# A change to a kernel

A Trainium2 kernel in Tile for eight cores. Each change is traced through the code before it is run; then its result is given, and at the end why.

## The inputs

From the reference program:

~~~python
D_MODEL = 1024
BATCH = 1
SEQ = 1024
DEPTH = 2
N_A_LAYERS = DEPTH // 2
N_B_LAYERS = DEPTH - N_A_LAYERS
RET_HEADS = 4
RET_QK_DIM = D_MODEL // RET_HEADS
RET_V_DIM = 2 * RET_QK_DIM
RET_CHUNK = 128
DIFF_HEAD_DIM = 64
DIFF_HEADS = D_MODEL // (2 * DIFF_HEAD_DIM)
Q_BLOCK = 128
D_FF = ((8 * D_MODEL // 3 + 127) // 128) * 128
CONV_WIDTH = 3
ROPE_BASE = 10000.0
EPS = 1e-6
kernel_name = "yoco_retention_diffattn_convffn"
_drawn_inputs = setup_float32
def setup_float32(seed: int = 0) -> dict:
    key = jax.random.key(0)
    ks = jax.random.split(key, 24)
    D, F = D_MODEL, D_FF
    ret_in = 2 * RET_HEADS * RET_QK_DIM + 2 * RET_HEADS * RET_V_DIM
    ret_v = RET_HEADS * RET_V_DIM
    diff_w = DIFF_HEADS * 2 * DIFF_HEAD_DIM
    def w(k, shape, fan_in):
        return jax.random.normal(k, shape, jnp.float32) * (fan_in ** -0.5)
    def gain(k, shape):
        return 1.0 + 0.02 * jax.random.normal(k, shape, jnp.float32)
    return {
        "x": jax.random.normal(ks[0], (BATCH, SEQ, D), jnp.float32),
        "a_norm_pre": gain(ks[1], (N_A_LAYERS, D)),
        "a_norm_post": gain(ks[2], (N_A_LAYERS, D)),
        "a_w_in": w(ks[3], (N_A_LAYERS, D, ret_in), D),
        "a_w_out": w(ks[4], (N_A_LAYERS, ret_v, D), ret_v),
        "kv_norm": gain(ks[5], (D,)),
        "w_kv": w(ks[6], (D, 2 * diff_w), D),
        "b_norm_pre": gain(ks[7], (N_B_LAYERS, D)),
        "b_norm_post": gain(ks[8], (N_B_LAYERS, D)),
        "b_w_q": w(ks[9], (N_B_LAYERS, D, diff_w), D),
        "b_lambda": 0.1 * jax.random.normal(ks[10], (N_B_LAYERS, 4, DIFF_HEAD_DIM), jnp.float32),
        "b_subln": gain(ks[11], (N_B_LAYERS, 2 * DIFF_HEAD_DIM)),
        "b_w_out": w(ks[12], (N_B_LAYERS, diff_w, D), diff_w),
        "ffn_norm_pre": gain(ks[13], (DEPTH, D)),
        "ffn_norm_post": gain(ks[14], (DEPTH, D)),
        "ffn_w_up": w(ks[15], (DEPTH, D, 2 * F), D),
        "ffn_conv_w": w(ks[16], (DEPTH, CONV_WIDTH, 2 * F), CONV_WIDTH),
        "ffn_conv_b": 0.02 * jax.random.normal(ks[17], (DEPTH, 2 * F), jnp.float32),
        "ffn_w_down": w(ks[18], (DEPTH, F, D), F),
    }
def setup_float32(seed=0):
    import zlib
    import numpy as np
    out = dict(_drawn_inputs(seed))
    spreads = {}
    factors = {'kv_norm': 3.107,
     'b_norm_pre': 4.824,
     'b_norm_post': 17.367,
     'b_subln': 13.553,
     'ffn_norm_post': 3.043}
    for name, (base, spread) in spreads.items():
        noise = np.random.default_rng([zlib.crc32(name.encode()), seed]).standard_normal(out[name].shape)
        drawn = base * np.exp(spread * noise) if base else spread * noise
        out[name] = __import__('jax').numpy.asarray(drawn.astype(out[name].dtype))
    for name, factor in factors.items():
        out[name] = (out[name] * factor).astype(out[name].dtype)
    return out
def setup_inputs():
    return {k: jnp.asarray(v).astype(jnp.bfloat16) for k, v in setup_float32(0).items()}
~~~

## The kernel

This version passes the check below. Parts that the changes do not touch are left out, as marked.

~~~python
import math
import numpy as np
from concourse import bass, mybir
BF = mybir.dt.bfloat16
H16 = mybir.dt.float16
F32 = mybir.dt.float32
I32 = mybir.dt.int32
ET = mybir.EngineType
AF = mybir.ActivationFunctionType
OP = mybir.AluOpType
AX = mybir.AxisListType
GROUPS = [list(range(8))]
D = 1024
S = 1024
C = 512
FF = 2816
FL = 352
EPS = 1e-6
FT = [(0, 128), (128, 128), (256, 96)]
def input_shard_spec():
    all8 = ("core_a", "core_b", "hbm")
    return {
        "a_w_out": (None, all8, None),
        "b_w_q": (None, None, all8),
        "b_w_out": (None, all8, None),
        "ffn_w_down": (None, all8, None),
    }
def _f16(a):
    return np.ascontiguousarray(a.astype(np.float16))
def _bf16(a):
    import ml_dtypes
    return np.ascontiguousarray(a.astype(ml_dtypes.bfloat16))
# ... lines 33 to 42 left out
def _rope_tables():
    half = 128
    inv = 1.0 / (10000.0 ** np.linspace(0.0, 1.0, half))
    ang = inv[:, None] * np.arange(S)[None, :]
    return _f16(np.stack([np.cos(ang), np.sin(ang)], axis=1))
class Plan:
    HOP = 120.0
    def __init__(self):
        self.t = {"pe": 0.0, "act": 0.0, "dve": 0.0}
        self.w = {}
        self.last = {}
    @staticmethod
    def span(ap):
        row = ap.ap[0][0]
        es = mybir.dt.size(ap.dtype)
        lo = ap.offset % row if row else ap.offset
        hi = lo + sum((n - 1) * abs(st) for st, n in list(ap.ap)[1:]) + 1
        return ap.tensor.name, lo * es, hi * es
    def rdy(self, ap):
        name, lo, hi = self.span(ap)
        return max([e for a, b, e, _ in self.w.get(name, ()) if a < hi and lo < b], default=0.0)
    def put(self, ap, end, eng=None):
        name, lo, hi = self.span(ap)
        self.w[name] = [x for x in self.w.get(name, ()) if x[0] < lo or x[1] > hi] + [(lo, hi, end, eng)]
    def op(self, eng, out, ins, dur):
        start = max([self.t[eng]] + [self.rdy(a) for a in ins])
        for a in ins + [out]:
            self.last[a.tensor.name] = max(self.last.get(a.tensor.name, 0.0), start + dur)
        start = max(start, self.rdy(out) - self.HOP)
        self.t[eng] = start + dur
        self.put(out, start + dur + self.HOP, eng)
def _n(ap):
    n = 1
    for d in ap.shape[1:]:
        n *= d
    return n
class Eng:
    def __init__(self, plan, eng, real):
        self.plan, self.eng, self.real = plan, eng, real
# ... lines 82 to 111 left out
def kernel(tc, ins, outs):
# ... lines 113 to 120 left out
    plan = Plan()
    T, A, V = Eng(plan, "pe", nc.tensor), Eng(plan, "act", nc.scalar), Eng(plan, "dve", nc.vector)
    lam_init = 0.8 - 0.6 * math.exp(-0.3)
    with (
# ... lines 125 to 130 left out
        tc.psum_pool(name="ps", bufs=4) as PS,
        tc.psum_pool(name="sc", bufs=2) as SC,
        tc.manual_schedule(engines={ET.PE, ET.Activation, ET.DVE, ET.SP}),
    ):
        pid = nc.sync.partition_id()
        slots1, slots2 = [None] * 4, [None] * 2
        def turn(tile, slots):
            old = slots.pop(0)
            slots.append(tile.tensor.name)
            if old is not None:
                plan.put(tile[:], plan.last.get(old, 0.0) + Plan.HOP)
            return tile
        def ps(shape=(128, 512), dt=F32):
            return turn(PS.tile(list(shape), dt, name="pst", tag="pst"), slots1)
        def ps2(shape=(128, 2, 512), dt=F32):
            return turn(SC.tile(list(shape), dt, name="sct", tag="sct"), slots2)
        xin = K1.tile([128, 1024], BF, name="xin", tag="act")
        for c in range(2):
            nc.sync.dma_start(out=xin[c * 64:(c + 1) * 64, :], in_=ins["x"][0, bass.ds(pid * 64 + c * C, 64), :])
        csth = W.tile([128, 2, 128], H16, name="csth")
        nc.scalar.dma_start(out=csth[:], in_=csth_d[:, :, :])
        cst = W.tile([128, 3, 128], BF, name="cst")
        nc.scalar.dma_start(out=cst[:], in_=cst_d[:, :, :])
        identb = cst[:, 0, :]
        ident = csth[:, 0, :]
        onesb = cst[:, 2, :]
        mneg = cst[:, 1, :]
        gains = W.tile([74, 128], BF, name="gains")
        gnames = [("a_norm_pre", 0), ("a_norm_post", 0), ("kv_norm", None), ("b_norm_pre", 0), ("b_norm_post", 0),
# ... lines 160 to 169 left out
        win = W.tile([128, 8, 1024], BF, name="win", tag="win")
# ... lines 171 to 174 left out
        rope = W.tile([128, 2, 1024], H16, name="rope", tag="rope")
# ... lines 176 to 178 left out
        dec = W.tile([128, 1024], H16, name="dec")
        nc.sync.dma_start(out=dec[:], in_=dec_d[bass.ds(pid, 1), :, :].rearrange("a p f -> (a p) f"))
        wao = W.tile([128, 2, 1024], BF, name="wao")
        nc.sync.dma_start(out=wao[:], in_=ins["a_w_out"][0].rearrange("(t p) f -> p t f", p=128))
        cwr = W.tile([16, FL], BF, name="cwr")
# ... lines 184 to 188 left out
        wup = [W.tile([128, 8, 2, FL], BF, name="wup0"), None]
        wdn = [W.tile([128, 3, 1024], BF, name=f"wdn{l}") for l in range(2)]
        wqkv = W.tile([128, 8, 384], BF, name="wqkv")
        wbo = W.tile([128, 1024], BF, name="wbo")
        lamt = W.tile([128, 4, 64], BF, name="lamt")
        def load_up(l):
            wu = ins["ffn_w_up"][l].rearrange("(t p) f -> p t f", p=128)
            for u in range(2):
                nc.sync.dma_start(out=wup[l][:, :, u, :], in_=wu[:, :, bass.ds(pid * FL + u * FF, FL)])
        def load_down(l):
            wd = ins["ffn_w_down"][l]
            nc.sync.dma_start(out=wdn[l][:, 0:2, :], in_=wd[0:256, :].rearrange("(t p) f -> p t f", p=128))
            nc.sync.dma_start(out=wdn[l][0:96, 2, :], in_=wd[256:352, :])
# ... lines 202 to 210 left out
        def rsqrt(dst, src, p, n, scale):
            pool = K1 if n == 256 else SM
            v = pool.tile([128, n], F32, name="nrv", tag=f"nrv{n}")
            V.tensor_scalar(out=v[:p], in0=src, scalar1=scale, scalar2=EPS, op0=OP.mult, op1=OP.add)
            i1 = pool.tile([128, n], I32, name="nri", tag=f"nri{n}")
            V.tensor_scalar(out=i1[:p], in0=v[:p].bitcast(I32), scalar1=1, scalar2=None, op0=OP.logical_shift_right)
            y = pool.tile([128, n], F32, name="nry", tag=f"nry{n}")
            V.tensor_scalar(out=y[:p].bitcast(I32), in0=i1[:p], scalar1=-1, scalar2=0x5F3759DF, op0=OP.mult, op1=OP.add)
            t = pool.tile([128, n], F32, name="nrt", tag=f"nrt{n}")
            V.tensor_tensor(out=t[:p], in0=y[:p], in1=y[:p], op=OP.mult)
            V.tensor_tensor(out=t[:p], in0=t[:p], in1=v[:p], op=OP.mult)
            q = pool.tile([128, n], F32, name="nrq", tag=f"nrq{n}")
            V.tensor_scalar(out=q[:p], in0=t[:p], scalar1=0.375, scalar2=-1.25, op0=OP.mult, op1=OP.add)
            V.tensor_tensor(out=q[:p], in0=q[:p], in1=t[:p], op=OP.mult)
            V.scalar_tensor_tensor(out=dst, in0=q[:p], scalar=1.875, in1=y[:p], op0=OP.add, op1=OP.mult)
        def evac(dst, src):
            A.copy(out=dst, in_=src)
        sqj = K2.tile([128, 1024], H16, name="sqj", tag="T2")
        ssx = SM.tile([128, 1], F32, name="ssx")
        A.activation(out=sqj[:], in_=xin[:], func=AF.Square, accum_out=ssx[:])
        rx = SM.tile([128, 1], F32, name="rx")
        rsqrt(rx[:], ssx[:], 128, 1, 1.0 / D)
        xn0 = K2.tile([128, 1024], H16, name="xn0", tag="T2")
        V.tensor_scalar(out=xn0[:], in0=xin[:], scalar1=rx[:], scalar2=None, op0=OP.mult)
        gp = ps([128, 80], BF)
        T.transpose(gp[:, 0:74], gains[:, :], identb[0:74, 0:74])
        gT = W.tile([128, 74], F32, name="gT")
        V.tensor_copy(out=gT[:], in_=gp[:, 0:74])
        gTh = W.tile([128, 74], H16, name="gTh")
        V.tensor_copy(out=gTh[:], in_=gT[:])
        def gbc(t, gi):
            return t[:, gi * 8:(gi + 1) * 8].unsqueeze(2).to_broadcast([128, 8, 64])
        xnp = ps2([128, 8, 128], H16)
        for f in range(8):
            T.transpose(xnp[:, f, :], xn0[:, f * 128:(f + 1) * 128], ident)
        xsend = [K1.tile([128, 8, 64], H16, name=f"xsend{c}", tag=("q2", "onT")[c]) for c in range(2)]
        for c in range(2):
            V.tensor_tensor(out=xsend[c][:], in0=xnp[:, :, c * 64:(c + 1) * 64], in1=gbc(gT, 0), op=OP.mult)
        def allgather(dst, src, c):
            with tc.collective(replica_groups=GROUPS, shared_outs=[dst[:]], sems=1, stream=f"s{c}") as cc:
                inc = cc.remote_dma_broadcast_einops(dst[:], src[:], remote_sem=cc.sems[0], repeat="R p f -> S p R f")
                cc.wait_inc(cc.sems[0], inc, acquire=[dst[:]])
            plan.put(dst[:], plan.rdy(src[:]) + 4300)
        def alltoall(dst, src, c):
            with tc.collective(replica_groups=GROUPS, shared_outs=[dst[:]], sems=1, stream=f"s{c}") as cc:
                inc = cc.remote_dma_broadcast_einops(dst[:], src[:], remote_sem=cc.sems[0], rearrange="R p S f -> S p R f")
                cc.wait_inc(cc.sems[0], inc, acquire=[dst[:]])
            plan.put(dst[:], plan.rdy(src[:]) + 4300)
        xT_tiles = {}
        def ag_x(c, src):
            dst = XT.tile([128, 8, 512], H16, name=f"xT{c}", tag=f"xT{c}")
            allgather(dst, src, c)
            xT_tiles[c] = dst
            return dst[:].rearrange("p r (f t) -> p r f t", f=8)
        xa = [ag_x(c, xsend[c][:].rearrange("p f t -> p (f t)")) for c in range(2)]
# ... lines 266 to 268 left out
        xres = [W.tile([128, 8, 64], F32, name=f"xres{c}") for c in range(2)]
        for c in range(2):
            A.copy(out=xres[c][:], in_=xp[:, :, c * 64:(c + 1) * 64])
        def scale_w(wt, gi):
            for t in range(8):
                nc.gpsimd.tensor_scalar(out=wt(t).bitcast(H16), in0=wt(t), scalar1=gT[:, gi * 8 + t:gi * 8 + t + 1], scalar2=None, op0=OP.mult)
        cvT = W.tile([128, 3, 16], F32, name="cvT")
        nlam = W.tile([128, 1], F32, name="nlam")
        subg = W.tile([128, 1], F32, name="subg")
        def setup_late():
            cvp = ps([128, 3, 16], BF)
            for i, (o, n) in enumerate(FT):
                T.transpose(cvp[:n, i, :], cwr[:, o:o + n], identb[0:16, 0:16])
            for i, (o, n) in enumerate(FT):
                V.tensor_copy(out=cvT[:n, i, :], in_=cvp[:n, i, :])
        def setup_lambda():
            lp = SM.tile([128, 2, 64], F32, name="lp")
            lv = lamt[:].rearrange("p (a b) e -> p a b e", b=2)
            V.tensor_tensor(out=lp[:], in0=lv[:, :, 0, :], in1=lv[:, :, 1, :], op=OP.mult)
            ls = SM.tile([128, 2], F32, name="ls")
            V.tensor_reduce(out=ls[:], in_=lp[:], axis=AX.X, op=OP.add)
            le = SM.tile([128, 2], F32, name="le")
# ... lines 291 to 294 left out
        kT = W.tile([128, 2, 1024], H16, name="kT")
        vv = W.tile([128, 8, 256], H16, name="vv")
        MM = 263.0
        def proj_fm(dst_ps, wt, x):
            for f in range(8):
                T.matmul(dst_ps, wt(f), x[:, :, f, :], start=(f == 0), stop=(f == 7))
        def tokens_flat(x):
            xv = K2.tile([128, 8, 512], H16, name="xv", tag="T8")
            for r in range(4):
                V.tensor_copy(out=xv[:, :, r * 128:(r + 1) * 128].rearrange("p f (r t) -> p r f t", r=2),
                                      in_=x[:, 2 * r:2 * r + 2, :, :])
            return xv
        def out_proj(msg, lhs, rhs, ni):
            tiles = {}
            def part(pr, idx):
                if pr not in tiles:
                    tiles[pr] = ps2()
                for u in range(2):
                    for i in idx:
                        T.matmul(tiles[pr][:, u, :], lhs(i, pr * 2 + u), rhs(i), start=(i == 0), stop=(i == ni - 1))
            def out(pr):
                evac(msg[:, :, pr * 2:pr * 2 + 2, :], tiles[pr][:].rearrange("p f (s t) -> p s f t", s=8))
            if ni == 1:
                for pr in range(4):
                    part(pr, [0])
                    yield plan.t["pe"]
                    out(pr)
                return
            for pr in range(2):
                part(pr, range(ni - 1))
                yield plan.t["pe"]
            for pr in range(2):
                part(pr, [ni - 1])
                yield plan.t["pe"]
                out(pr)
            for pr in (2, 3):
                part(pr, range(ni))
                yield plan.t["pe"]
                out(pr)
        def stage_p1(c, x):
            tok = slice(c * C, (c + 1) * C)
            cosb = rope[:, 0:1, tok].to_broadcast([128, 2, 512])
            sinb = rope[:, 1:2, tok].to_broadcast([128, 2, 512])
            qT = K2.tile([128, 2, 512], H16, name="qT", tag="pt0")
            for which in range(2):
                p = ps2()
                for hf in range(2):
                    col = which * 256 + hf * 128
                    proj_fm(p[:, hf, :], lambda f: win[:, f, col:col + 128], x)
                    yield plan.t["pe"]
                raw = K2.tile([128, 2, 512], H16, name="raw")
                A.copy(out=raw[:], in_=p[:])
                ta = K2.tile([128, 2, 512], H16, name="ta")
                tb = K1.tile([128, 2, 512], H16, name="tb")
                V.tensor_tensor(out=ta[:], in0=raw[:], in1=cosb, op=OP.mult)
                V.tensor_tensor(out=tb[:], in0=raw[:], in1=sinb, op=OP.mult)
                dst = [qT[:, 0, :], qT[:, 1, :]] if which == 0 else [kT[:, 0, tok], kT[:, 1, tok]]
                V.tensor_tensor(out=dst[0], in0=ta[:, 0, :], in1=tb[:, 1, :], op=OP.subtract)
                V.tensor_tensor(out=dst[1], in0=tb[:, 0, :], in1=ta[:, 1, :], op=OP.add)
                if which == 0:
                    xv = tokens_flat(x)
            p = ps2([128, 4, 256])
            for m in range(4):
                for f in range(8):
                    T.matmul(p[:, m, :], xv[:, f, m * 128:(m + 1) * 128], win[:, f, 512:768],
                                     start=(f == 0), stop=(f == 7))
                yield plan.t["pe"]
            A.copy(out=vv[:, c * 4:c * 4 + 4, :], in_=p[:])
            gps = ps2()
            sg = K2.tile([128, 2, 512], H16, name="sg")
            for e in range(2):
                proj_fm(gps[:, e, :], lambda f: win[:, f, 768 + e * 128:768 + (e + 1) * 128], x)
                yield plan.t["pe"]
            A.activation(out=sg[:], in_=gps[:], func=AF.Silu)
            sT = K2.tile([128, 8, 512], H16, name="sT", tag="T8")
            njb = 4 * (c + 1)
            for jb in range(njb):
                lo = max(0, jb * 128 - c * C)
                n = C - lo
                off = c * C + lo - jb * 128
                p = ps()
                for dk in range(2):
                    T.matmul(p[:, :n], kT[:, dk, jb * 128:(jb + 1) * 128], qT[:, dk, lo:C],
                                     start=(dk == 0), stop=(dk == 1))
                yield plan.t["pe"]
                V.tensor_tensor(out=sT[:, jb, lo:C], in0=p[:, :n], in1=dec[:, off:off + n], op=OP.mult)
            gat = K1.tile([128, 2, 512], H16, name="gat", tag="act")
            sq = K1.tile([128, 2, 512], BF, name="rsq")
            msg = K2.tile([128, 8, 9, 64], H16, name="msg")
            for e in range(2):
                op_ = ps()
                for jb in range(njb):
                    lo = max(0, jb * 128 - c * C)
                    T.matmul(op_[:, lo:C], vv[:, jb, e * 128:(e + 1) * 128], sT[:, jb, lo:C],
                                     start=(jb == 0), stop=(jb == njb - 1))
                yield plan.t["pe"]
                V.tensor_tensor(out=gat[:, e, :], in0=op_[:], in1=sg[:, e, :], op=OP.mult)
                A.activation(out=sq[:, e, :], in_=op_[:], func=AF.Square)
            yield from out_proj(msg, lambda i, f: wao[:, i, f * 128:(f + 1) * 128], lambda i: gat[:, i, :], 2)
            sp = ps()
            for e in range(2):
                T.matmul(sp[:], onesb, sq[:, e, :], start=(e == 0), stop=(e == 1))
            yield plan.t["pe"]
            evac(msg[:, :, 8, :].bitcast(BF), sp[:].rearrange("p (s t) -> p s t", s=8))
            return msg
        def ex_first(msg, c):
            rcv = RV.tile([128, 8, 576], H16, name=f"rcv{c}", tag=f"rcv{c}")
            alltoall(rcv, msg[:].rearrange("p s f t -> p s (f t)"), c)
            yield plan.rdy(rcv[:])
            rv = rcv[:].rearrange("p (h u) f -> p h u f", u=2)
            hs = K1.tile([128, 4, 8, 64], H16, name="hs", tag="T4")
            hq = K1.tile([128, 4, 64], F32, name="hq", tag="nrq256")
            V.tensor_tensor(out=hq[:], in0=rv[:, :, 0, 512:576].bitcast(BF), in1=rv[:, :, 1, 512:576].bitcast(BF), op=OP.add)
            V.tensor_tensor(out=hs[:].rearrange("p h f t -> p h (f t)"), in0=rv[:, :, 0, 0:512], in1=rv[:, :, 1, 0:512], op=OP.add)
            r4 = K1.tile([128, 256], H16, name="r4")
            rsqrt(r4[:], hq[:].rearrange("p h t -> p (h t)"), 128, 256, 1.0 / 512)
            yield plan.rdy(r4[:])
            r4v = r4[:].rearrange("p (h t) -> p h t", h=4)
            for h in range(4):
                V.tensor_tensor(out=hs[:, h, :, :], in0=hs[:, h, :, :],
                                        in1=r4v[:, h, :].unsqueeze(1).to_broadcast([128, 8, 64]), op=OP.mult)
            h2 = K2.tile([128, 2, 512], H16, name="h2", tag="T2")
            hv = hs[:].rearrange("p h f t -> p h (f t)")
            V.tensor_tensor(out=h2[:], in0=hv[:, 0:2], in1=hv[:, 2:4], op=OP.add)
            y = K1.tile([128, 8, 64], H16, name="ysum")
            V.tensor_tensor(out=y[:].rearrange("p f t -> p (f t)"), in0=h2[:, 0], in1=h2[:, 1], op=OP.add)
            yield plan.rdy(y[:])
            return y
        def ex_sum(msg, c):
            y = K1.tile([128, 8, 64], H16, name="ysum")
# ... lines 425 to 432 left out
        def square(src):
            sq = K1.tile([128, 8, 64], BF, name="esq")
            A.activation(out=sq[:], in_=src, func=AF.Square)
            return sq
        def token_rstd(sq, dt):
            p = ps()
            for f in range(8):
                T.matmul(p[:, 0:64], onesb, sq[:, f, :], start=(f == 0), stop=(f == 7))
            yield plan.rdy(p[:, 0:64])
            r = SM.tile([128, 64], dt, name="trs", tag=f"trs{dt}")
            rsqrt(r[:], p[:, 0:64], 128, 64, 1.0 / D)
            return r[:].unsqueeze(1).to_broadcast([128, 8, 64])
        def post(y, c, gi, last=False):
            sq = square(y[:])
            yg = K2.tile([128, 8, 64], H16, name="yg", tag="yg")
# ... lines 448 to 450 left out
            y2 = K2.tile([128, 8, 64], H16, name="y2", tag="yg")
            V.tensor_tensor(out=y2[:], in0=yg[:], in1=r1, op=OP.mult)
            if last:
                xo = K1.tile([128, 8, 64], BF, name="xo", tag="xn")
                V.tensor_tensor(out=xo[:], in0=xres[c][:], in1=y2[:], op=OP.add)
                yield plan.rdy(xo[:])
                return xo
            V.tensor_tensor(out=xres[c][:], in0=xres[c][:], in1=y2[:], op=OP.add)
            yield plan.rdy(xres[c][:])
            sq = square(xres[c][:])
            yield plan.rdy(sq[:])
            r2 = yield from token_rstd(sq, F32)
            xn = K1.tile([128, 8, 64], H16, name="xn", tag="xn")
            V.tensor_tensor(out=xn[:], in0=xres[c][:], in1=r2, op=OP.mult)
            return xn
        halo = [W.tile([128, 6, 2], H16, name=f"halo{l}") for l in range(2)]
        def stage_f(l, c, x):
            act = K1.tile([128, 3, 512], H16, name="act", tag="act")
            for i, (o, n) in enumerate(FT):
                hb = K2.tile([128, 2, 514], H16, name="hb")
                hc = K2.tile([128, 2, 512], H16, name="hc", tag="raw")
                hv = halo[l][:n, i * 2:i * 2 + 2, :]
                if c == 0:
                    V.memset(hb[:n, :, 0:2], 0.0)
                else:
                    V.tensor_copy(out=hb[:n, :, 0:2], in_=hv)
                for u in range(2):
                    p = ps()
                    for f in range(8):
                        T.matmul(p[:n, :], wup[l][:, f, u, o:o + n].bitcast(H16), x[:, :, f, :], start=(f == 0), stop=(f == 7))
                    yield plan.t["pe"]
                    A.copy(out=hb[:n, u, 2:514], in_=p[:n, :])
                    cv = cvT[:, i, l * 8 + u:l * 8 + 8:2]
                    A.activation(out=hc[:n, u, :], in_=p[:n, :], func=AF.Identity, scale=cv[:n, 2:3], bias=cv[:n, 3:4])
                    t1 = K2.tile([128, 2, 512], H16, name="t1", tag="ta")
                    for j in (1, 0):
                        V.tensor_scalar(out=t1[:n, j, :], in0=hb[:n, u, j:j + 512], scalar1=cv[:n, j:j + 1], scalar2=None, op0=OP.mult)
                    V.tensor_tensor(out=t1[:n, 0, :], in0=t1[:n, 0, :], in1=t1[:n, 1, :], op=OP.add)
                    V.tensor_tensor(out=hc[:n, u, :], in0=hc[:n, u, :], in1=t1[:n, 0, :], op=OP.add)
                if c == 0:
                    V.tensor_copy(out=hv, in_=hb[:n, :, 512:514])
                sg = K2.tile([128, 512], H16, name="sgf", tag="sg")
                A.activation(out=sg[:n], in_=hc[:n, 0, :], func=AF.Silu)
                V.tensor_tensor(out=act[:n, i, :], in0=sg[:n], in1=hc[:n, 1, :], op=OP.mult)
            msg = K2.tile([128, 8, 8, 64], H16, name="msg")
            yield from out_proj(msg, lambda i, f: wdn[l][:FT[i][1], i, f * 128:(f + 1) * 128], lambda i: act[:FT[i][1], i, :], 3)
            return msg
        k2 = {}
        def stage_q(c, x):
            if c == 0:
                k2["t"] = W.tile([128, 2, 1024], H16, name="k2v2", tag="rope")
            k2T = k2["t"][:, 0, :]
            v2 = k2["t"][:, 1, :].rearrange("p (a b) -> p a b", a=8)
            tok = slice(c * C, (c + 1) * C)
            xv = tokens_flat(x)
            p = ps()
            proj_fm(p[:], lambda f: wqkv[:, f, 0:128].bitcast(H16), x)
            q2 = K1.tile([128, 512], H16, name="q2")
            yield plan.t["pe"]
            A.mul(out=q2[:], in_=p[:], mul=0.125)
            p = ps()
            proj_fm(p[:], lambda f: wqkv[:, f, 128:256].bitcast(H16), x)
            yield plan.t["pe"]
            V.tensor_copy(out=k2T[:, tok], in_=p[:])
            p = ps()
            for m in range(4):
                for f in range(8):
                    T.matmul(p[:, m * 128:(m + 1) * 128], xv[:, f, m * 128:(m + 1) * 128], wqkv[:, f, 256:384].bitcast(H16),
                                     start=(f == 0), stop=(f == 7))
            yield plan.t["pe"]
            A.copy(out=v2[:, c * 4:(c + 1) * 4, :], in_=p[:].rearrange("p (a b) -> p a b", a=4))
            osb = K1.tile([128, 4, 128], H16, name="osb", tag="osb")
            oss = SM.tile([128, 4], F32, name="oss")
            def scores(m):
                t = c * 4 + m
                wd = (t + 1) * 128
                pr = []
                lsum = SM.tile([128, 2], F32, name="lsum")
                for u in range(2):
                    sp = ps2([128, 1024])
                    rows = slice(u * 64, (u + 1) * 64)
                    for n0 in range(0, wd, 512):
                        n1 = min(wd, n0 + 512)
                        last = n1 == wd
                        T.matmul(sp[:, n0:n1], q2[rows, m * 128:(m + 1) * 128], k2T[rows, n0:n1], start=True, stop=not last)
                        if last:
                            T.matmul(sp[:, wd - 128:wd], identb, mneg, start=False, stop=True)
                    nm = SM.tile([128, 1], F32, name="nm")
                    V.tensor_reduce(out=nm[:], in_=sp[:, 0:wd], axis=AX.X, op=OP.max, negate=True)
                    pt = K2.tile([128, 1024], H16, name=f"pt{u}")
                    A.activation(out=pt[:, 0:wd], in_=sp[:, 0:wd], func=AF.Exp, bias=nm[:], accum_out=lsum[:, u:u + 1])
                    pr.append(pt)
                rl = SM.tile([128, 2], F32, name="rl")
                V.reciprocal(out=rl[:], in_=lsum[:])
                d0 = K2.tile([128, 128], H16, name="dg0")
                V.tensor_scalar(out=d0[:], in0=ident, scalar1=rl[:, 0:1], scalar2=None, op0=OP.mult)
                d1 = K2.tile([128, 128], H16, name="dg1")
                V.tensor_scalar(out=d1[:], in0=ident, scalar1=rl[:, 1:2], scalar2=nlam[:], op0=OP.mult, op1=OP.mult)
                return pr, d0, d1
            def attend(m, st):
                pr, d0, d1 = st
                t = c * 4 + m
                aT = K2.tile([128, 8, 128], H16, name="aT")
                for k0 in range(0, t + 1, 4):
                    k1 = min(t + 1, k0 + 4)
                    ap_ = ps()
                    for kb in range(k0, k1):
                        dst = ap_[:, (kb - k0) * 128:(kb - k0 + 1) * 128]
                        T.matmul(dst, pr[0][:, kb * 128:(kb + 1) * 128], d0[:], start=True, stop=False)
                        T.matmul(dst, pr[1][:, kb * 128:(kb + 1) * 128], d1[:], start=False, stop=True)
                    evac(aT[:, k0:k1, :], ap_[:, 0:(k1 - k0) * 128].rearrange("p (a b) -> p a b", b=128))
                return aT
            def value(m, aT):
                t = c * 4 + m
                op_ = ps()
                for kb in range(t + 1):
                    T.matmul(op_[:, 0:128], aT[:, kb, :], v2[:, kb, :], start=(kb == 0), stop=(kb == t))
                V.tensor_copy(out=osb[:, m, :], in_=op_[:, 0:128])
                oj = K2.tile([128, 128], H16, name="oj")
                A.activation(out=oj[:], in_=op_[:, 0:128], func=AF.Square, accum_out=oss[:, m:m + 1])
            st = {0: scores(0)}
            yield plan.t["pe"]
            aT = {}
            for m in range(4):
                if m < 3:
                    st[m + 1] = scores(m + 1)
                    yield plan.t["pe"]
                aT[m] = attend(m, st[m])
                yield plan.t["pe"]
                if m > 0:
                    value(m - 1, aT[m - 1])
                    yield plan.t["pe"]
            value(3, aT[3])
            ro = SM.tile([128, 4], F32, name="ro")
            rsqrt(ro[:], oss[:], 128, 4, 1.0 / 128)
            op_ = ps()
            for m in range(4):
                dr = K2.tile([128, 128], H16, name="dr")
                V.tensor_scalar(out=dr[:], in0=ident, scalar1=ro[:, m:m + 1], scalar2=None, op0=OP.mult)
                T.matmul(op_[:, m * 128:(m + 1) * 128], osb[:, m, :], dr[:], start=True, stop=True)
            onT = K1.tile([128, 512], H16, name="onT")
            V.tensor_scalar(out=onT[:], in0=op_[:], scalar1=subg[:], scalar2=None, op0=OP.mult)
            yield plan.t["pe"]
            msg = K2.tile([128, 8, 8, 64], H16, name="msg")
            yield from out_proj(msg, lambda i, f: wbo[:, f * 128:(f + 1) * 128], lambda i: onT[:], 1)
            return msg
        def finish(c, xo):
            tp = ps([128, 4, 128], BF)
            for f in range(8):
                u = f // 4
                T.transpose(tp[u * 64:(u + 1) * 64, f % 4, :], xo[:, f, :], identb)
            osend = K1.tile([128, 512], BF, name="osend", tag="osb")
            V.tensor_copy(out=osend[:], in_=tp[:].rearrange("p f t -> p (f t)"))
            og = XT.tile([128, 8, 512], BF, name=f"xT{c}", tag=f"xT{c}")
# ... lines 605 to 608 left out
        stages = [
            (lambda c, x: stage_p1(c, x), ex_first, 1),
            (lambda c, x: stage_f(0, c, x), ex_sum, 7),
            (lambda c, x: stage_q(c, x), ex_sum, 4),
            (lambda c, x: stage_f(1, c, x), ex_sum, 8),
        ]
        def exchange(s, c, msg):
            y = yield from stages[s][1](msg, c)
            last = s == 3
            xn = yield from post(y, c, stages[s][2], last)
            if last:
                finish(c, xn)
                return
            xa[c] = ag_x(c, xn[:].rearrange("p f t -> p (f t)"))
            yield plan.rdy(xT_tiles[c][:])
        def before(s, c):
            if (s, c) == (0, 0):
                scale_w(lambda t: wup[0][:, t, :, :].rearrange("p u f -> p (u f)"), 5)
            if (s, c) == (0, 1):
                setup_late()
            if (s, c) == (1, 0):
                wup[1] = W.tile([128, 8, 2, FL], BF, name="wup1", tag="win")
                load_up(1)
                scale_w(lambda t: wqkv[:, t, 0:128], 3)
                scale_w(lambda t: wqkv[:, t, 128:384], 2)
            if (s, c) == (2, 0):
                setup_lambda()
                scale_w(lambda t: wup[1][:, t, :, :].rearrange("p u f -> p (u f)"), 6)
        live = {}
        def advance(c):
            try:
                live[c][0] = next(live[c][1])
            except StopIteration:
                del live[c]
        def catch_up(t):
            while True:
                due = [c for c in live if live[c][0] <= t]
                if not due:
                    return
                advance(min(due, key=lambda c: live[c][0]))
        for s in range(4):
            for c in range(2):
                while c in live:
                    catch_up(min(v[0] for v in live.values()))
                before(s, c)
                gen = stages[s][0](c, xa[c])
                while True:
                    try:
                        clock = next(gen)
                    except StopIteration as e:
                        msg = e.value
                        break
                    catch_up(clock)
                live[c] = [0.0, exchange(s, c, msg)]
                advance(c)
        while live:
            catch_up(min(v[0] for v in live.values()))
~~~

## The check

Each version is built for the chip and then run in the instruction-level simulator with its race detector on. The run must end, and the outputs must be finite and agree with the reference within bounds. A version can fail by a data race, a semaphore race, a deadlock, NaN or inf, wrong values, a read of memory that it has not written, or a refusal by the build. The simulator fills memory that was never written with NaN and refuses most reads of bytes that still belong to an earlier tile. Tile gives a tile its slot at its first write; tiles of one tag take their slots in the order in which the code first writes them, while other ready work may be reordered; a deadlock over slots is found when the kernel is built.

## Change 1, to the kernel above

~~~diff
--- before.py
+++ after.py
@@ -140,11 +140,13 @@
             if old is not None:
                 plan.put(tile[:], plan.last.get(old, 0.0) + Plan.HOP)
             return tile
+        def sc_next():
+            return slots2[0]
         def ps(shape=(128, 512), dt=F32):
             return turn(PS.tile(list(shape), dt, name="pst", tag="pst"), slots1)
         def ps2(shape=(128, 2, 512), dt=F32):
             return turn(SC.tile(list(shape), dt, name="sct", tag="sct"), slots2)
-        xin = K1.tile([128, 1024], BF, name="xin", tag="act")
+        xin = K2.tile([128, 1024], BF, name="xin", tag="act")
         for c in range(2):
             nc.sync.dma_start(out=xin[c * 64:(c + 1) * 64, :], in_=ins["x"][0, bass.ds(pid * 64 + c * C, 64), :])
         csth = W.tile([128, 2, 128], H16, name="csth")
@@ -243,7 +245,7 @@
         xnp = ps2([128, 8, 128], H16)
         for f in range(8):
             T.transpose(xnp[:, f, :], xn0[:, f * 128:(f + 1) * 128], ident)
-        xsend = [K1.tile([128, 8, 64], H16, name=f"xsend{c}", tag=("q2", "onT")[c]) for c in range(2)]
+        xsend = [K1.tile([128, 8, 64], H16, name=f"xsend{c}", tag=("xo", "onT")[c]) for c in range(2)]
         for c in range(2):
             V.tensor_tensor(out=xsend[c][:], in0=xnp[:, :, c * 64:(c + 1) * 64], in1=gbc(gT, 0), op=OP.mult)
         def allgather(dst, src, c):
@@ -315,6 +317,7 @@
             def out(pr):
                 evac(msg[:, :, pr * 2:pr * 2 + 2, :], tiles[pr][:].rearrange("p f (s t) -> p s f t", s=8))
             if ni == 1:
+                yield "gap", plan.rdy(rhs(0))
                 for pr in range(4):
                     part(pr, [0])
                     yield plan.t["pe"]
@@ -323,6 +326,7 @@
             for pr in range(2):
                 part(pr, range(ni - 1))
                 yield plan.t["pe"]
+            yield "gap", plan.rdy(rhs(ni - 1))
             for pr in range(2):
                 part(pr, [ni - 1])
                 yield plan.t["pe"]
@@ -335,15 +339,15 @@
             tok = slice(c * C, (c + 1) * C)
             cosb = rope[:, 0:1, tok].to_broadcast([128, 2, 512])
             sinb = rope[:, 1:2, tok].to_broadcast([128, 2, 512])
-            qT = K2.tile([128, 2, 512], H16, name="qT", tag="pt0")
+            qT = K2.tile([128, 2, 512], H16, name="qT")
             for which in range(2):
-                p = ps2()
+                raw = K2.tile([128, 2, 512], H16, name="raw")
                 for hf in range(2):
+                    p = ps()
                     col = which * 256 + hf * 128
-                    proj_fm(p[:, hf, :], lambda f: win[:, f, col:col + 128], x)
+                    proj_fm(p[:], lambda f: win[:, f, col:col + 128], x)
                     yield plan.t["pe"]
-                raw = K2.tile([128, 2, 512], H16, name="raw")
-                A.copy(out=raw[:], in_=p[:])
+                    A.copy(out=raw[:, hf, :], in_=p[:])
                 ta = K2.tile([128, 2, 512], H16, name="ta")
                 tb = K1.tile([128, 2, 512], H16, name="tb")
                 V.tensor_tensor(out=ta[:], in0=raw[:], in1=cosb, op=OP.mult)
@@ -353,19 +357,21 @@
                 V.tensor_tensor(out=dst[1], in0=tb[:, 0, :], in1=ta[:, 1, :], op=OP.add)
                 if which == 0:
                     xv = tokens_flat(x)
-            p = ps2([128, 4, 256])
-            for m in range(4):
-                for f in range(8):
-                    T.matmul(p[:, m, :], xv[:, f, m * 128:(m + 1) * 128], win[:, f, 512:768],
-                                     start=(f == 0), stop=(f == 7))
+            for m2 in range(2):
+                p = ps([128, 2, 256])
+                for mm in range(2):
+                    m = m2 * 2 + mm
+                    for f in range(8):
+                        T.matmul(p[:, mm, :], xv[:, f, m * 128:(m + 1) * 128], win[:, f, 512:768],
+                                 start=(f == 0), stop=(f == 7))
                 yield plan.t["pe"]
-            A.copy(out=vv[:, c * 4:c * 4 + 4, :], in_=p[:])
-            gps = ps2()
+                A.copy(out=vv[:, c * 4 + m2 * 2:c * 4 + m2 * 2 + 2, :], in_=p[:])
             sg = K2.tile([128, 2, 512], H16, name="sg")
             for e in range(2):
-                proj_fm(gps[:, e, :], lambda f: win[:, f, 768 + e * 128:768 + (e + 1) * 128], x)
+                p = ps()
+                proj_fm(p[:], lambda f: win[:, f, 768 + e * 128:768 + (e + 1) * 128], x)
                 yield plan.t["pe"]
-            A.activation(out=sg[:], in_=gps[:], func=AF.Silu)
+                A.activation(out=sg[:, e, :], in_=p[:], func=AF.Silu)
             sT = K2.tile([128, 8, 512], H16, name="sT", tag="T8")
             njb = 4 * (c + 1)
             for jb in range(njb):
@@ -378,9 +384,10 @@
                                      start=(dk == 0), stop=(dk == 1))
                 yield plan.t["pe"]
                 V.tensor_tensor(out=sT[:, jb, lo:C], in0=p[:, :n], in1=dec[:, off:off + n], op=OP.mult)
-            gat = K1.tile([128, 2, 512], H16, name="gat", tag="act")
+            gat = K2.tile([128, 2, 512], H16, name="gat", tag="act")
             sq = K1.tile([128, 2, 512], BF, name="rsq")
             msg = K2.tile([128, 8, 9, 64], H16, name="msg")
+            yield "gap", plan.rdy(sT[:, njb - 1, :])
             for e in range(2):
                 op_ = ps()
                 for jb in range(njb):
@@ -398,7 +405,7 @@
             evac(msg[:, :, 8, :].bitcast(BF), sp[:].rearrange("p (s t) -> p s t", s=8))
             return msg
         def ex_first(msg, c):
-            rcv = RV.tile([128, 8, 576], H16, name=f"rcv{c}", tag=f"rcv{c}")
+            rcv = RV.tile([128, 8, 576], H16, name=f"rcv{c}", tag="rcv")
             alltoall(rcv, msg[:].rearrange("p s f t -> p s (f t)"), c)
             yield plan.rdy(rcv[:])
             rv = rcv[:].rearrange("p (h u) f -> p h u f", u=2)
@@ -465,7 +472,7 @@
             return xn
         halo = [W.tile([128, 6, 2], H16, name=f"halo{l}") for l in range(2)]
         def stage_f(l, c, x):
-            act = K1.tile([128, 3, 512], H16, name="act", tag="act")
+            act = K2.tile([128, 3, 512], H16, name="act", tag="act")
             for i, (o, n) in enumerate(FT):
                 hb = K2.tile([128, 2, 514], H16, name="hb")
                 hc = K2.tile([128, 2, 512], H16, name="hc", tag="raw")
@@ -498,99 +505,126 @@
         k2 = {}
         def stage_q(c, x):
             if c == 0:
-                k2["t"] = W.tile([128, 2, 1024], H16, name="k2v2", tag="rope")
-            k2T = k2["t"][:, 0, :]
-            v2 = k2["t"][:, 1, :].rearrange("p (a b) -> p a b", a=8)
+                ka_ = W.tile([128, 2, 1024], H16, name="ka", tag="rope")
+                k2["k"] = ka_
+                k2["v"] = W.tile([128, 8, 129], H16, name="v2")
+                V.memset(ka_[64:65, :, :], 1.0)
+                V.memset(k2["v"][:, :, 128:129], 1.0)
+            ka, v2 = k2["k"], k2["v"]
             tok = slice(c * C, (c + 1) * C)
+            nkb = 4 * (c + 1)
             xv = tokens_flat(x)
             p = ps()
             proj_fm(p[:], lambda f: wqkv[:, f, 0:128].bitcast(H16), x)
-            q2 = K1.tile([128, 512], H16, name="q2")
             yield plan.t["pe"]
-            A.mul(out=q2[:], in_=p[:], mul=0.125)
+            qa = K2.tile([128, 2, 512], H16, name="qa")
+            for u in range(2):
+                A.mul(out=qa[0:64, u, :], in_=p[u * 64:(u + 1) * 64, :], mul=0.125)
             p = ps()
             proj_fm(p[:], lambda f: wqkv[:, f, 128:256].bitcast(H16), x)
             yield plan.t["pe"]
-            V.tensor_copy(out=k2T[:, tok], in_=p[:])
+            for u in range(2):
+                V.tensor_copy(out=ka[0:64, u, tok], in_=p[u * 64:(u + 1) * 64, :])
             p = ps()
             for m in range(4):
                 for f in range(8):
                     T.matmul(p[:, m * 128:(m + 1) * 128], xv[:, f, m * 128:(m + 1) * 128], wqkv[:, f, 256:384].bitcast(H16),
-                                     start=(f == 0), stop=(f == 7))
+                             start=(f == 0), stop=(f == 7))
             yield plan.t["pe"]
-            A.copy(out=v2[:, c * 4:(c + 1) * 4, :], in_=p[:].rearrange("p (a b) -> p a b", a=4))
-            osb = K1.tile([128, 4, 128], H16, name="osb", tag="osb")
-            oss = SM.tile([128, 4], F32, name="oss")
-            def scores(m):
-                t = c * 4 + m
-                wd = (t + 1) * 128
-                pr = []
-                lsum = SM.tile([128, 2], F32, name="lsum")
-                for u in range(2):
+            A.copy(out=v2[:, c * 4:(c + 1) * 4, 0:128], in_=p[:].rearrange("p (a b) -> p a b", a=4))
+            nm = SM.tile([128, 2, 4], F32, name="nm")
+            nmh = SM.tile([128, 2, 4], H16, name="nmh")
+            def maxrow(u):
+                pm = ps()
+                for m in range(4):
+                    T.matmul(pm[64:65, m * 128:(m + 1) * 128], nmh[:, u, m:m + 1], ident, start=True, stop=True)
+                A.copy(out=qa[64:65, u, :], in_=pm[64:65, :])
+            for u in range(2):
+                for m in range(4):
+                    wd = (c * 4 + m + 1) * 128
                     sp = ps2([128, 1024])
-                    rows = slice(u * 64, (u + 1) * 64)
                     for n0 in range(0, wd, 512):
                         n1 = min(wd, n0 + 512)
                         last = n1 == wd
-                        T.matmul(sp[:, n0:n1], q2[rows, m * 128:(m + 1) * 128], k2T[rows, n0:n1], start=True, stop=not last)
+                        T.matmul(sp[:, n0:n1], qa[0:64, u, m * 128:(m + 1) * 128], ka[0:64, u, n0:n1], start=True, stop=not last)
                         if last:
                             T.matmul(sp[:, wd - 128:wd], identb, mneg, start=False, stop=True)
-                    nm = SM.tile([128, 1], F32, name="nm")
-                    V.tensor_reduce(out=nm[:], in_=sp[:, 0:wd], axis=AX.X, op=OP.max, negate=True)
-                    pt = K2.tile([128, 1024], H16, name=f"pt{u}")
-                    A.activation(out=pt[:, 0:wd], in_=sp[:, 0:wd], func=AF.Exp, bias=nm[:], accum_out=lsum[:, u:u + 1])
-                    pr.append(pt)
-                rl = SM.tile([128, 2], F32, name="rl")
-                V.reciprocal(out=rl[:], in_=lsum[:])
-                d0 = K2.tile([128, 128], H16, name="dg0")
-                V.tensor_scalar(out=d0[:], in0=ident, scalar1=rl[:, 0:1], scalar2=None, op0=OP.mult)
-                d1 = K2.tile([128, 128], H16, name="dg1")
-                V.tensor_scalar(out=d1[:], in0=ident, scalar1=rl[:, 1:2], scalar2=nlam[:], op0=OP.mult, op1=OP.mult)
-                return pr, d0, d1
-            def attend(m, st):
-                pr, d0, d1 = st
-                t = c * 4 + m
-                aT = K2.tile([128, 8, 128], H16, name="aT")
-                for k0 in range(0, t + 1, 4):
-                    k1 = min(t + 1, k0 + 4)
-                    ap_ = ps()
-                    for kb in range(k0, k1):
-                        dst = ap_[:, (kb - k0) * 128:(kb - k0 + 1) * 128]
-                        T.matmul(dst, pr[0][:, kb * 128:(kb + 1) * 128], d0[:], start=True, stop=False)
-                        T.matmul(dst, pr[1][:, kb * 128:(kb + 1) * 128], d1[:], start=False, stop=True)
-                    evac(aT[:, k0:k1, :], ap_[:, 0:(k1 - k0) * 128].rearrange("p (a b) -> p a b", b=128))
-                return aT
-            def value(m, aT):
-                t = c * 4 + m
-                op_ = ps()
-                for kb in range(t + 1):
-                    T.matmul(op_[:, 0:128], aT[:, kb, :], v2[:, kb, :], start=(kb == 0), stop=(kb == t))
-                V.tensor_copy(out=osb[:, m, :], in_=op_[:, 0:128])
-                oj = K2.tile([128, 128], H16, name="oj")
-                A.activation(out=oj[:], in_=op_[:, 0:128], func=AF.Square, accum_out=oss[:, m:m + 1])
-            st = {0: scores(0)}
-            yield plan.t["pe"]
-            aT = {}
+                    yield plan.t["pe"]
+                    V.tensor_reduce(out=nm[:, u, m:m + 1], in_=sp[:, 0:wd], axis=AX.X, op=OP.max, negate=True)
+                    if m < 3 or u == 0:
+                        yield "gap", plan.last[sc_next()]
+                V.tensor_copy(out=nmh[:, u, :], in_=nm[:, u, :])
+            yield "gap", plan.rdy(nmh[:, 0, :])
+            maxrow(0)
+            yield "gap", plan.rdy(qa[64:65, 0, :])
+            pT = []
+            for u in range(2):
+                if u == 1:
+                    yield "gap", max(plan.rdy(nmh[:, 1, :]), plan.rdy(nm[:, 1, :]))
+                    maxrow(1)
+                    yield "gap", plan.rdy(qa[64:65, 1, :])
+                pt = K2.tile([128, 8, 512], H16, name="pT", tag="T8")
+                pT.append(pt)
+                for k0 in range(0, nkb, 2):
+                    sp = ps2()
+                    los = []
+                    for kk in range(2):
+                        kb = k0 + kk
+                        lo = max(0, kb * 128 - c * C)
+                        los.append(lo)
+                        diag = kb >= c * 4
+                        T.matmul(sp[:, kk, lo:C], ka[0:65, u, kb * 128:(kb + 1) * 128], qa[0:65, u, lo:C], start=True, stop=not diag)
+                        if diag:
+                            T.matmul(sp[:, kk, lo:lo + 128], mneg, identb, start=False, stop=True)
+                    yield plan.t["pe"]
+                    if los == [0, 0]:
+                        A.activation(out=pt[:, k0:k0 + 2, :], in_=sp[:], func=AF.Exp)
+                    else:
+                        for kk in range(2):
+                            A.activation(out=pt[:, k0 + kk, los[kk]:C], in_=sp[:, kk, los[kk]:C], func=AF.Exp)
+                    yield "gap", plan.last[sc_next()]
+            osb = K1.tile([128, 4, 128], H16, name="osb", tag="osb")
+            oss = SM.tile([128, 4], F32, name="oss")
+            rl = SM.tile([128, 4, 2], F32, name="rl")
+            c1 = SM.tile([128, 4], F32, name="c1")
+            avs = []
+            for j in range(2):
+                yield "gap", plan.rdy(pT[1][:, c * 4 + 2 * j + 1, (2 * j + 1) * 128:(2 * j + 2) * 128])
+                av = ps2()
+                avs.append(av)
+                for mm in range(2):
+                    m = 2 * j + mm
+                    t = c * 4 + m
+                    for u in range(2):
+                        for kb in range(t + 1):
+                            T.matmul(av[:, mm, u * 129:(u + 1) * 129], pT[u][:, kb, m * 128:(m + 1) * 128], v2[:, kb, :],
+                                     start=(kb == 0), stop=(kb == t))
+                    yield plan.t["pe"]
+                avv = av[:, :, 0:258].rearrange("p m (u e) -> p m u e", u=2)
+                V.reciprocal(out=rl[:, 2 * j:2 * j + 2, :], in_=avv[:, :, :, 128])
+                V.tensor_scalar(out=c1[:, 2 * j:2 * j + 2], in0=rl[:, 2 * j:2 * j + 2, 1], scalar1=nlam[:], scalar2=None, op0=OP.mult)
+                for mm in range(2):
+                    m = 2 * j + mm
+                    V.tensor_scalar(out=osb[:, m, :], in0=av[:, mm, 0:128], scalar1=rl[:, m, 0:1], scalar2=None, op0=OP.mult)
+                for mm in range(2):
+                    m = 2 * j + mm
+                    V.scalar_tensor_tensor(out=osb[:, m, :], in0=av[:, mm, 129:257], scalar=c1[:, m:m + 1], in1=osb[:, m, :], op0=OP.mult, op1=OP.add)
+                for mm in range(2):
+                    m = 2 * j + mm
+                    oj = K2.tile([128, 128], BF, name="oj")
+                    A.activation(out=oj[:], in_=osb[:, m, :], func=AF.Square, accum_out=oss[:, m:m + 1])
+            ro = SM.tile([128, 4], F32, name="ro")
+            yield "gap", plan.rdy(oss[:])
+            rsqrt(ro[:], oss[:], 128, 4, 1.0 / 128)
+            on = K1.tile([128, 4, 128], H16, name="on")
             for m in range(4):
-                if m < 3:
-                    st[m + 1] = scores(m + 1)
-                    yield plan.t["pe"]
-                aT[m] = attend(m, st[m])
-                yield plan.t["pe"]
-                if m > 0:
-                    value(m - 1, aT[m - 1])
-                    yield plan.t["pe"]
-            value(3, aT[3])
-            ro = SM.tile([128, 4], F32, name="ro")
-            rsqrt(ro[:], oss[:], 128, 4, 1.0 / 128)
-            op_ = ps()
+                V.tensor_scalar(out=on[:, m, :], in0=osb[:, m, :], scalar1=ro[:, m:m + 1], scalar2=None, op0=OP.mult)
+            yield "gap", plan.rdy(on[:])
+            op_ = ps([128, 4, 128], H16)
             for m in range(4):
-                dr = K2.tile([128, 128], H16, name="dr")
-                V.tensor_scalar(out=dr[:], in0=ident, scalar1=ro[:, m:m + 1], scalar2=None, op0=OP.mult)
-                T.matmul(op_[:, m * 128:(m + 1) * 128], osb[:, m, :], dr[:], start=True, stop=True)
+                T.transpose(op_[:, m, :], on[:, m, :], ident)
             onT = K1.tile([128, 512], H16, name="onT")
-            V.tensor_scalar(out=onT[:], in0=op_[:], scalar1=subg[:], scalar2=None, op0=OP.mult)
-            yield plan.t["pe"]
+            V.tensor_scalar(out=onT[:], in0=op_[:].rearrange("p m t -> p (m t)"), scalar1=subg[:], scalar2=None, op0=OP.mult)
             msg = K2.tile([128, 8, 8, 64], H16, name="msg")
             yield from out_proj(msg, lambda i, f: wbo[:, f * 128:(f + 1) * 128], lambda i: onT[:], 1)
             return msg
@@ -646,20 +680,41 @@
                 if not due:
                     return
                 advance(min(due, key=lambda c: live[c][0]))
-        for s in range(4):
-            for c in range(2):
-                while c in live:
-                    catch_up(min(v[0] for v in live.values()))
-                before(s, c)
-                gen = stages[s][0](c, xa[c])
-                while True:
-                    try:
-                        clock = next(gen)
-                    except StopIteration as e:
-                        msg = e.value
-                        break
-                    catch_up(clock)
-                live[c] = [0.0, exchange(s, c, msg)]
-                advance(c)
+        order = [(s, c) for s in range(4) for c in range(2)]
+        heads = {0: 6, 1: 4, 2: 3, 3: 4}
+        begun, steps = {}, {}
+        def begin(k):
+            if k not in begun:
+                before(*k)
+                begun[k] = stages[k[0]][0](k[1], xa[k[1]])
+                steps[k] = 0
+        def fill(i, need):
+            while plan.t["pe"] + 300 < need and i + 1 < len(order):
+                catch_up(plan.t["pe"])
+                k = order[i + 1]
+                if k[1] in live or plan.rdy(xT_tiles[k[1]][:]) > plan.t["pe"] + 300:
+                    break
+                begin(k)
+                if steps[k] >= heads[k[0]]:
+                    break
+                steps[k] += 1
+                next(begun[k])
+            catch_up(need)
+        for i, (s, c) in enumerate(order):
+            while c in live:
+                catch_up(min(v[0] for v in live.values()))
+            begin((s, c))
+            while True:
+                try:
+                    v = next(begun[s, c])
+                except StopIteration as e:
+                    msg = e.value
+                    break
+                if isinstance(v, tuple):
+                    fill(i, v[1])
+                else:
+                    catch_up(v)
+            live[c] = [0.0, exchange(s, c, msg)]
+            advance(c)
         while live:
             catch_up(min(v[0] for v in live.values()))
~~~

### Trace

1. The hunks in order:
 - `sc_next` returns `slots2[0]`; `xin` moves from K1 to K2, tag `act`.
 - `xsend[0]` moves from tag `q2` to a new K1 tag `xo`.
 - `out_proj` yields `("gap", time)` before its last contraction part.
 - `stage_p1`: q, k, v and gate projections use one-bank `ps()` tiles; `qT` has its own tag; `gat` goes to K2; a gap precedes the `sT` product.
 - `ex_first`: tag `rcv` for both halves.
 - `stage_f`: `act` goes to K2.
 - `stage_q`: rewritten with `ka`, `qa` (row 64 augmented), `v2` with a ones column, `pT` on tag T8, and `av` on tag sct.
 - Driver: `begin` and `fill` run the head of the next stage inside gaps.

2. Left out: pool declarations, `ex_sum`, part of `post` and `finish`, `__getattr__`, `setup_lambda`. Buffer counts of K1, K2 and RV are therefore unseen. The names suggest 1 and 2.

3. Space. Added bytes per partition, taking K2 as two slots: `act` 3072, `qT` 4096, `qa` 4096, `on` 1024, `xo` 1024, `v2` 2064, which is 15376. Removed: `pt0`, `pt1` 8192, `aT` 4096, `dg0`, `dg1`, `dr` 1536, `q2` 1024, which is 14848. The net is about +0.5 KiB. `rcv` on one tag saves the slots of the other; the total cannot be formed.

4. Does row 64 get its bytes before use? `V.memset(ka_[64:65, :, :], 1.0)` covers both u and all 1024 columns. `maxrow(u)` multiplies `nmh[:, u, m:m+1]` (K=128, M=1) by `ident`, so `pm[64:65]` holds the negated maxima, and `A.copy` puts them in `qa[64:65, u, :]`. Output partition 64 is a legal column tile: the Trainium skill's TensorE page gives starts 0/32/64/96. Rows 0:64 of `ka` and `qa` come from the u loops, PSUM partitions 0 or 64 to SBUF 0. K=65 starts at partition 0. All rows read are written.

5. Is the transposed mask right? Formerly `identb, mneg` added mneg[q,k]; `matmul(sp[:, kk, lo:lo + 128], mneg, identb)` adds its transpose to the [k,q] block, which is what is needed. The same f16 maximum enters numerator and denominator, so its rounding cancels, and exp stays near or below 1.

6. `pT` coverage. c=0, k0=0: los is [0,128], two separate exps; k0=2: [256,384]. c=1, k0=0: los is [0,0], one exp of both banks; the last pair, k0=6, has [256,384]. `av` reads kb ≤ t at columns m*128 onwards; kb*128 - c*512 ≤ m*128, so every column read was written.

7. PSUM groups. In `av[:, mm, u*129:(u+1)*129]`, u=0 ends at column 129 and u=1 at 258 of a 512-column bank. u=1's start clears written bits of the bank, but u=0's group has already stopped and its data remain (the PSUM page of the Trainium skill: bits are cleared, not data). `pm` holds four complete one-matmul groups. In the scores, each bank's group is closed before another opens in it.

8. Normalisation. `avv[:, :, :, 128]` is [128,2,2], matching `rl[:, 2j:2j+2, :]`. Column 128 is the sum from the ones column, which is set by memset and left untouched by the copy to `0:128`. `c1` is rl times `nlam`, as `d1` was. `scalar_tensor_tensor` has one PSUM tensor and one SBUF tensor, within the one-PSUM-input rule. The transposes of `on` give [e,t], the layout the diagonal product had. VectorE reads the f16 PSUM tile, which is allowed.

9. Can a head run into held PSUM? At an `out_proj` gap both sct slots are held by `tiles[0]`, `tiles[1]`. The heads stop after 6, 4 or 3 yields. stage_p1's six are q(2), k(2), v(2), all `ps()`; stage_f's and stage_q's heads also use only `ps()`. No head asks for sct.
 A stopped head leaves one pst tile unread. A p1 host then makes `op_` twice and `sp` once, three tiles for four slots. A q host makes at most two `pm` and one `op_`. An f host makes none. `fill` requires `k[1] not in live`, so no other exchange is holding a pst tile then.

10. Head tags in SBUF. (0,1) inside (0,0): T8 runs xv, sT, xv; the third reuses the first, whose readers are already in the code. `sg` is not reached in p1's head. (1,0) inside (0,1): one `sgf` beside the live `sg`, two slots; one `act` beside `gat`. `wup1` takes tag `win` after all projections of (0,1) stand in the code, since the gap follows the gate loop. `ka` takes `rope` after (0,1) has finished.

11. Could (2,1)'s `xv` deadlock against `pT`? T8 would have xv, pT0, pT1 and then xv again. If the head starts between pT1's first write and the last `av` product, the new xv would wait for pT0, while PE meets its v projection ahead of the `av` reads: a cycle with two slots. If it starts in the score phase and completes all three steps, pT0 and pT1 find released slots.
 What decides is whether x(2,1) can be there. Exchange (1,1) enters `live` just before (2,0), and `fill` breaks while `1 in live` or xT is unready. The plan charges 6000 for `ex_sum`, 4300 for allgather, and between them two squares, two `token_rstd` with nine dependent VectorE ops each, and adds, each carrying 120 of HOP: roughly 18 to 20 thousand.
 Stage (2,0) needs about 7 thousand for projections, 4 to 5 for eight scores, 1 for `maxrow` and about 4 for exps, near 16 to 17. The `av` gaps wait on exps mostly complete, so `plan.t["pe"] + 300 < need` is seldom true there. The later gaps (`oss`, `on`, `rhs(0)`) come after every `pT` read in the code. The margin is not large, but it points to the safe side.

12. Driver correctness. Heads are counted so that `next` never ends a generator and never returns a tuple inside a head. `plan.last[sc_next()]` is keyed by a tile name already used by `Eng` calls; by stage_q both entries are filled. `begin` runs `before` once per stage. Every core runs the same program, so collective order agrees.

13. `rcv` shared by both halves: (0,1)'s exchange starts a whole stage later, and its DVE reads follow its own yield, so waiting for (0,0)'s release cannot block (0,0)'s reads. Tile orders the reuse.

14. Weighing: no wrong operand, unwritten byte or numeric fault was found. The riskiest access is (2,1)'s `xv` in T8 while `pT` lives; the line `if k[1] in live or plan.rdy(xT_tiles[k[1]][:]) > plan.t["pe"] + 300:` appears to keep it out by timing rather than by structure. The forecast is a pass, with deadlock as the main alternative.

Verdict before the run: it passes the check (chance of passing: 66 in 100).

### Result

The version passed the check.

## Why change 1 passed

A near version deadlocked:

~~~text
concourse.bass_interp.DeadlockException: Deadlock detected!
Tile rcv1_720 (needed by I-721, InstRemoteDMABroadcastHostgenTriggerAnt from kernel.py::257) is waiting for a slot of tag 'rcv' of pool 'rv' (bufs=1); all of that tag's slots are held by rcv0_442.
Tile wup1_725 (needed by I-726, InstDMACopy from kernel.py::199) is waiting for a slot of tag 'win' of pool 'w' (bufs=1); all of that tag's slots are held by win_139.
Tile sct_417 (needed by I-418, InstMatmult from kernel.py::85) is waiting for a slot of tag 'sct' (without tag= or offset=, a tile's tag is its name) of pool 'sc' (bufs=2); all of that tag's slots are held by sct_391, sct_414.
[cut]
~~~

From that version to this one:

~~~diff
--- before.py
+++ after.py
@@ -342,11 +342,11 @@
             qT = K2.tile([128, 2, 512], H16, name="qT")
             for which in range(2):
-                p = ps2()
+                raw = K2.tile([128, 2, 512], H16, name="raw")
                 for hf in range(2):
+                    p = ps()
                     col = which * 256 + hf * 128
-                    proj_fm(p[:, hf, :], lambda f: win[:, f, col:col + 128], x)
+                    proj_fm(p[:], lambda f: win[:, f, col:col + 128], x)
                     yield plan.t["pe"]
-                raw = K2.tile([128, 2, 512], H16, name="raw")
-                A.copy(out=raw[:], in_=p[:])
+                    A.copy(out=raw[:, hf, :], in_=p[:])
                 ta = K2.tile([128, 2, 512], H16, name="ta")
                 tb = K1.tile([128, 2, 512], H16, name="tb")
@@ -358,17 +358,19 @@
                 if which == 0:
                     xv = tokens_flat(x)
-            p = ps2([128, 4, 256])
-            for m in range(4):
-                for f in range(8):
-                    T.matmul(p[:, m, :], xv[:, f, m * 128:(m + 1) * 128], win[:, f, 512:768],
-                                     start=(f == 0), stop=(f == 7))
+            for m2 in range(2):
+                p = ps([128, 2, 256])
+                for mm in range(2):
+                    m = m2 * 2 + mm
+                    for f in range(8):
+                        T.matmul(p[:, mm, :], xv[:, f, m * 128:(m + 1) * 128], win[:, f, 512:768],
+                                 start=(f == 0), stop=(f == 7))
                 yield plan.t["pe"]
-            A.copy(out=vv[:, c * 4:c * 4 + 4, :], in_=p[:])
-            gps = ps2()
+                A.copy(out=vv[:, c * 4 + m2 * 2:c * 4 + m2 * 2 + 2, :], in_=p[:])
             sg = K2.tile([128, 2, 512], H16, name="sg")
             for e in range(2):
-                proj_fm(gps[:, e, :], lambda f: win[:, f, 768 + e * 128:768 + (e + 1) * 128], x)
+                p = ps()
+                proj_fm(p[:], lambda f: win[:, f, 768 + e * 128:768 + (e + 1) * 128], x)
                 yield plan.t["pe"]
-            A.activation(out=sg[:], in_=gps[:], func=AF.Silu)
+                A.activation(out=sg[:, e, :], in_=p[:], func=AF.Silu)
             sT = K2.tile([128, 8, 512], H16, name="sT", tag="T8")
             njb = 4 * (c + 1)
~~~

Rule, from the code and the message: `sct` has two slots, a slot returns only after its tile's last reader, and PE follows written order under `manual_schedule`. A head that `fill` stops must therefore leave no `sct` tile unread where the host needs both slots before the head resumes.

In the near version `stage_p1` called `p = ps2()` once for both halves and issued `A.copy(out=raw[:], in_=p[:])` only after the second. `fill` can stop after one yield, once PE time comes within 300 of `need`.

The message has `sct_417` waiting on `sct_391` and `sct_414`. The numbering likely runs thus. `sct_391` is the q tile of (0,1), stopped after eight matmuls (392 to 399). The two `op_` rounds of (0,0) take seven numbers each (400 to 413). `sct_414` is `tiles[0]`, with matmuls 415 and 416. `sct_417` is `tiles[1]`, needed by I-418. The second half of 391 and the closing matmuls of 414 come later on PE, so neither slot returns. The `rcv` and `win` waits likely follow from that.

Here each projection takes `p = ps()`, from another pool of four, and `A.copy(out=raw[:, hf, :], in_=p[:])` follows each half. The v tiles changed likewise: with six head steps the old `ps2([128, 4, 256])` would have been left after two of its four blocks. A stopped head now holds one `pst` tile, and `sct` stays with the host.

On a chip. No chip run of this version is shown, and a pass in the simulator leaves that open.

The trace in hindsight. Step 9 decided it: "No head asks for sct", and one unread `pst` tile leaves room for three more. It looked at the `out_proj` gap; the near version likely lost its slot earlier, at the gap before the `op_` loop, which the same line closes.

Step 9 is false in "At an `out_proj` gap both sct slots are held": with `ni == 1` the gap comes before any `part`, so `tiles` is empty. Step 11's "nine dependent VectorE ops" is false: `rsqrt` issues eight.

Step 11's times were guesses. The pass settles that this build has no T8 cycle; other timings were not run. Step 2 left RV's buffer count unseen; the near version's message gives `bufs=1` for the pool of `rcv`. Steps 3 and 11 also leaned on left-out pool lines and `ex_sum`.

To carry over. When a driver interleaves the head of one stage into another on an in-order engine, list at every yield where it may stop which pool slots stay unread, and check that the host can still get every slot it needs before the head resumes.
